# A change to a kernel

A Trainium2 kernel in Tile. Each change is traced through the code before it is run; then its result is given, and at the end why.

## The reference

~~~python
import numpy as np
def setup_inputs():
    batch, seq, dim = 32, 512, 1024
    return {
        "x": np.random.randn(batch, seq, dim).astype(np.float32),
        "divisor": float(dim),
    }
def reference(x: np.ndarray, divisor: float) -> np.ndarray:
    return (np.sum(x, axis=-1) / divisor).astype(np.float32)
import numpy as _np_drawn
_drawn = setup_inputs
def setup_inputs():
    _np_drawn.random.seed(247205658)
    return _drawn()
~~~

## The kernel

This version passes the check below.

~~~python
from contextlib import ExitStack
import concourse.bass as bass
import concourse.tile as tile
from concourse import bass_utils, mybir
from concourse._compat import with_exitstack
F32 = mybir.dt.float32
ADD = mybir.AluOpType.add
COPY = mybir.ActivationFunctionType.Copy
AX = mybir.AxisListType.X
SP = mybir.EngineType.SP
def start_loads_at_once(nc):
    first, body = nc.main_func.blocks[0], nc.main_func.blocks[1]
    loads = []
    for i in body.instructions:
        if i.engine == SP:
            if type(i).__name__ != "InstDMACopy" or (i.sync_info and i.sync_info.on_wait):
                break
            loads.append(i)
    names = {i.name for i in loads}
    assert names
    body.instructions = [i for i in body.instructions if i.name not in names]
    at = next(
        k for k, i in enumerate(first.instructions) if i.engine == SP and type(i).__name__ == "InstDrain"
    )
    first.instructions = first.instructions[:at] + loads + first.instructions[at:]
@with_exitstack
def kernel_body(
    ctx: ExitStack,
    tc: tile.TileContext,
    x: bass.AP,
    divisor: float,
    out: bass.AP,
):
    nc = tc.nc
    nc.at_finalize(start_loads_at_once)
    xf = x.flatten_outer_dims()
    N, D = xf.shape
    P = nc.NUM_PARTITIONS
    scale = 1.0 / float(divisor)
    J = N // P
    assert J * P == N
    F, L = 15, 16
    M = J - F - L
    W = M + L
    x_first = bass.AP(tensor=x.tensor, offset=0, ap=[[F * D, P], [D, F], [1, D]])
    x_main = bass.AP(tensor=x.tensor, offset=P * F * D, ap=[[W * D, P], [D, M], [1, D]])
    x_last = bass.AP(tensor=x.tensor, offset=P * F * D + M * D, ap=[[W * D, P], [D, L], [1, D]])
    o_first = bass.AP(tensor=out.tensor, offset=0, ap=[[F, P], [1, F]])
    o_main = bass.AP(tensor=out.tensor, offset=P * F, ap=[[W, P], [1, M]])
    o_last = bass.AP(tensor=out.tensor, offset=P * F + M, ap=[[W, P], [1, L]])
    def room(name, *shape):
        return nc.alloc_sbuf_tensor(name, [P, *shape], F32).ap()
    base = -(-nc.sbuf_base // 32) * 32
    room("pad", -base % 1024 // 4)
    assert nc.sbuf_base % 1024 == 0
    c = 512
    bulk = [room(f"bulk{i}", r, D) for i, r in enumerate((16, 16, 16))]
    pa = room("pa", D + c)
    pb = room("pb", D - c + 16)[:, : D - c + 2]
    res0 = room("res0", F)
    res = room("res", M)
    fin = room("fin", L)
    junk = [nc.alloc_psum_tensor(f"junk{i}", [P, D], F32).ap() for i in range(4)]
    loads = []
    sems = {}
    def sem(name):
        sems[name] = nc.alloc_semaphore(name)
        return sems[name]
    in_bulk = [sem(f"in_bulk{i}") for i in range(3)]
    in_pa, in_pb = (sem(f"in_{n}") for n in ("pa", "pb"))
    out_first, out_main = sem("out_first"), sem("out_main")
    dve, act, pool = sem("by_dve"), sem("by_act"), sem("by_pool")
    done = sem("done")
    landed = nc.alloc_semaphore("landed")
    n = 0
    main = [(2, 0)] + [(16, 0)] * 5 + [(15, 4)]
    first = [(15, 6)]
    last = [(10, 4), (4, 1)]
    assert sum(r for r, _ in first) == F
    assert sum(r for r, _ in main) == M and sum(r for r, _ in last) == L - 2
    for part, src, dst, by in (
        (main, x_main, res, 1.0), (first, x_first, res0, 1.0), (last, x_last, fin, scale)
    ):
        j = 0
        for rows, on_act in part:
            t, s, slot = bulk[n % 3][:, :rows, :], in_bulk[n % 3], n
            n += 1
            loads.append((t, s, src[:, j : j + rows, :], on_act, dst[:, j : j + rows], by, slot))
            j += rows
    for t, s, src, *_ in loads[:3]:
        i = nc.sync.dma_start(out=t, in_=src).then_inc(s, 16)
        tc.no_tile_sem_insts.add(i.ins.name)
    tc.close()
    tc.compile()
    done_dve, done_act = {}, {}
    d = a = 0
    for k, (t, s, src, on_act, dst, by, slot) in enumerate(loads):
        rows = t.shape[1]
        d += 1 if by == 1.0 else rows - on_act
        a += on_act
        done_dve[k], done_act[k] = d, a
    arrived, seen = [], {}
    for t, s, *_ in loads:
        seen[s.num] = seen.get(s.num, 0) + 16
        arrived.append(seen[s.num])
    for k, (t, s, src, on_act, dst, by, slot) in enumerate(loads):
        if k < 3:
            continue
        if slot is not None:
            nc.sync.wait_ge(dve, done_dve[k - 3])
            if done_act[k - 3]:
                nc.sync.wait_ge(act, done_act[k - 3])
            nc.sync.wait_ge(s, arrived[k] - 16)
        nc.sync.dma_start(out=t, in_=src).then_inc(s, 16)
    x_two = bass.AP(tensor=x.tensor, offset=x_last.offset + (L - 2) * D, ap=[[W * D, P], [1, 2 * D]])
    nc.sync.dma_start(out=pa, in_=x_two[:, : D + c]).then_inc(in_pa, 16)
    nc.sync.dma_start(out=pb[:, : D - c], in_=x_two[:, D + c :]).then_inc(in_pb, 16)
    nc.sync.wait_ge(pool, 2)
    nc.sync.dma_start(out=o_main, in_=res).then_inc(out_main, 16)
    nc.sync.wait_ge(pool, 3)
    nc.sync.dma_start(out=o_first, in_=res0).then_inc(out_first, 16)
    nc.gpsimd.memset(pb[:, D - c :], 0.0).then_inc(pool)
    k = len(main) - 1
    nc.gpsimd.wait_ge(dve, done_dve[k])
    nc.gpsimd.wait_ge(act, done_act[k])
    nc.gpsimd.tensor_scalar_mul(out=res, in0=res, scalar1=scale).then_inc(pool)
    k += len(first)
    nc.gpsimd.wait_ge(act, done_act[k])
    nc.gpsimd.wait_ge(dve, done_dve[k])
    nc.gpsimd.tensor_scalar_mul(out=res0, in0=res0, scalar1=scale).then_inc(pool)
    a = 0
    def row_on_act(src, by, dst, count):
        if a >= len(junk):
            nc.scalar.wait_ge(act, a - len(junk) + 1)
        nc.scalar.activation(junk[a % len(junk)], src, COPY, scale=by, accum_out=dst).then_inc(count)
    for k, (t, s, src, on_act, dst, by, slot) in enumerate(loads):
        rows = t.shape[1]
        for r in range(rows - on_act, rows):
            if r == rows - on_act:
                nc.scalar.wait_ge(s, arrived[k])
            row_on_act(t[:, r, :], by, dst[:, r : r + 1], act)
            a += 1
    nc.scalar.wait_ge(in_pa, 16)
    row_on_act(pa[:, :D], scale, fin[:, L - 2 : L - 1], done)
    def both_halves(dst, src, by):
        h = src.shape[-1] // 2
        return nc.vector.tensor_tensor_reduce(
            out=src[:, :h], in0=src[:, :h], in1=src[:, h:], scale=by, scalar=0.0,
            op0=ADD, op1=ADD, accum_out=dst,
        )
    for k, (t, s, src, on_act, dst, by, slot) in enumerate(loads):
        m = t.shape[1] - on_act
        nc.vector.wait_ge(s, arrived[k])
        if by == 1.0:
            nc.vector.reduce_sum(out=dst[:, :m], in_=t[:, :m, :], axis=AX).then_inc(dve)
        else:
            for r in range(m):
                both_halves(dst[:, r : r + 1], t[:, r, :], by).then_inc(dve)
    nc.vector.wait_ge(in_pa, 16)
    nc.vector.wait_ge(pool, 1)
    both_halves(pb[:, D - c : D - c + 1], pa[:, D:], 1.0).then_inc(dve)
    d += 1
    nc.vector.wait_ge(in_pb, 16)
    nc.vector.wait_ge(dve, d)
    both_halves(fin[:, L - 1 :], pb, scale).then_inc(done)
    nc.sync.wait_ge(done, 2)
    nc.sync.dma_start(out=o_last, in_=fin).then_inc(landed, 16)
    for s in (out_first, out_main):
        nc.sync.wait_ge(s, 16)
    ids = [s.num for s in sems.values()]
    assert max(ids) - min(ids) + 1 == len(ids)
    nc.sync.sem_clear(range(min(ids), max(ids) + 1))
    nc.sync.wait_ge(landed, 16).then_inc(landed, -16)
_INS = ['x', 'divisor']
_OUTS = [((32, 512), 'float32')]
_NUMBERS = {'divisor': 1024.0}
def kernel(**inputs):
    import numpy as _np
    import concourse.bacc as _bacc
    import concourse.tile as _tile
    from concourse import mybir as _mybir
    from concourse.bass_utils import run_bass_kernel_spmd as _run
    nc = _bacc.Bacc("TRN2", target_bir_lowering=False, num_devices=1)
    arrays, args = {}, []
    for name in _INS:
        if name in _NUMBERS:
            args.append(_NUMBERS[name])
            continue
        a = _np.ascontiguousarray(inputs[name])
        if a.dtype.kind in "iu":
            a = a.astype(_np.int64)
        arrays[f"in_{name}_dram"] = a
        args.append(nc.dram_tensor(f"in_{name}_dram", a.shape, _mybir.dt.from_np(a.dtype), kind="ExternalInput").ap())
    for i, (shape, dtype) in enumerate(_OUTS):
        dt = _mybir.dt.from_np(_np.dtype(dtype))
        args.append(nc.dram_tensor(f"out_{i}_dram", shape, dt, kind="ExternalOutput").ap())
    with _tile.TileContext(nc) as tc:
        kernel_body(tc, *args)
    r = _run(nc, [arrays], core_ids=[0])
    got = tuple(r.results[0][f"out_{i}_dram"] for i in range(len(_OUTS)))
    return got[0]
~~~

## The check

Each version is built for the chip and then run in the instruction-level simulator with its race detector on. The run must end, and the outputs must be finite and agree with the reference within bounds. A version can fail by a data race, a semaphore race, a deadlock, NaN or inf, wrong values, a read of memory that it has not written, or a refusal by the build. The simulator fills memory that was never written with NaN and refuses most reads of bytes that still belong to an earlier tile. Tile gives a tile its slot at its first write; tiles of one tag take their slots in the order in which the code first writes them, while other ready work may be reordered; a deadlock over slots is found when the kernel is built.

## Change 1, to the kernel above

~~~diff
--- before.py
+++ after.py
@@ -60,7 +60,8 @@
     res0 = room("res0", F)
     res = room("res", M)
     fin = room("fin", L)
-    junk = [nc.alloc_psum_tensor(f"junk{i}", [P, D], F32).ap() for i in range(4)]
+    junk = [nc.alloc_psum_tensor(f"junk{i}", [P, D], F32).ap() for i in range(3)]
+    warm = nc.alloc_psum_tensor("warm", [P, 512], F32).ap()
     loads = []
     sems = {}
     def sem(name):
@@ -142,6 +143,10 @@
             a += 1
     nc.scalar.wait_ge(in_pa, 16)
     row_on_act(pa[:, :D], scale, fin[:, L - 2 : L - 1], done)
+    one = nc.const_aps.tensor(1.0, (P, 512), F32)
+    nc.tensor.wait_ge(loads[-2][1], arrived[-2])
+    for _ in range(6):
+        nc.tensor.matmul(warm, lhsT=one[:, :P], rhs=one, start=True, stop=True)
     def both_halves(dst, src, by):
         h = src.shape[-1] // 2
         return nc.vector.tensor_tensor_reduce(
~~~

### Trace

1. The hunks, in order.
   - Hunk 1 cuts `junk` from four to three PSUM tensors of [128, 1024] fp32 and adds `warm`, [128, 512] fp32 in PSUM.
   - Hunk 2 adds PE code after ScalarE's last row: a constant view `one`, a wait on `loads[-2][1]`, and six matmuls into `warm`. None of them carries a `then_inc`.

2. PSUM space. One `junk` tensor is 4096 bytes per partition, so two banks; three take six banks. `warm` is 2048 bytes, one bank. The total is 7 of 8 banks (14 KiB of 16), less than the old 16 KiB. All earlier sizes are whole banks, so `warm` starts on a bank boundary and shares no bank with `junk`.

3. Does the three-deep rotation still protect `junk`? The guard is `nc.scalar.wait_ge(act, a - len(junk) + 1)`.
   - Trips a=0, 1, 2 take junk0 to junk2 with no wait.
   - Trip a=3 reuses junk0 and waits act >= 1, which trip 0 supplies.
   - Trip a=8 reuses junk2, last used by a=5, and waits act >= 6, the count after trip 5.
   - The ACT rows number 4+6+4+1 = 15, so the `in_pa` row runs at a=15, reuses junk0 from a=12 and waits act >= 13.
   
   `len(junk)` carries the change, and every reuse follows its previous writer.

4. Matmul operands. `one[:, :P]` is [128, 128] and `one` is [128, 512]; the output is [128, 512] fp32, exactly one bank, and both inputs have 128 partitions. PE reads SBUF and writes PSUM, and an fp32 matmul loads its own weights. `one` comes from the builder's constant pool; the code that fills that pool is not printed, so no fault is drawn from it. `one` has no reader other than PE.

5. Do the six writes to `warm` collide? All are PE matmuls on the full array with `start=True, stop=True`. The Trainium skill's PSUM page states that matmuls start and complete in program order, so the writes land in issue order. No ScalarE or VectorE instruction touches `warm`, and the values are never read.

6. Which value does PE wait for? `loads` holds 7 main, 1 first and 2 last entries, ten in all. `loads[-2]` is index 8, with 8 % 3 = 2, so the semaphore is `in_bulk2`. Loads 2, 5 and 8 increment it, giving arrived 16, 32, 48. The new line waits in_bulk2 >= 48. SP issues load 8 after waiting in_bulk2 >= 32, so 48 means all three have landed. The wait can be met, and no different mix of increments meets it early.

7. Is the wait ordered with the clear? At the end SP runs `nc.sync.sem_clear(range(min(ids), max(ids) + 1))`. `in_bulk` semaphores are made through `sem(...)`, so they are in that range. Everything SP waits for beforehand:
   - `done >= 2`: one increment from ScalarE's `in_pa` row, one from VectorE's last `both_halves`;
   - `pool >= 2` and `pool >= 3`: GpSimd;
   - `out_first` and `out_main` at 16: SP's own DMAs.
   
   PE increments none of these.

8. The old waiters for comparison. VectorE's and ScalarE's waits on in_bulk2 precede their `done` increments on their own queues; GpSimd's waits on `dve` and `act` precede its last `pool` increment; SP's own waits precede the clear in SP's stream. Each is therefore ahead of the clear. PE's wait has no such chain: the engines are unsynchronized, and nothing after `nc.tensor.wait_ge(loads[-2][1], arrived[-2])` reports back to SP.

9. Could timing close it? After load 8 lands there remain load 9, the pa and pb transfers and the output stores, so PE would normally see 48 long before the clear. That is time, not order. Were PE late, in_bulk2 would read 0 and the wait would never be met. A detector that follows ordering finds the wait and the clear unordered on every schedule.

10. Remaining places. `landed` is outside `sems`, so the contiguity assert over `ids` is undisturbed. `a` stays 15 through the PE code. `start_loads_at_once` moves only the leading SP loads, so PE code is untouched.

11. Weighing. Space, rotation, shapes and matmul order close. The one fault is PE's wait on in_bulk2, with no path to `sem_clear`. A hang is only possible on a very late PE, whereas the missing order is certain. The forecast is a semaphore race between the new wait and the final clear.

Verdict before the run: it fails with a semaphore race (chance of passing: 8 in 100).

### Result

The version failed with a semaphore race.

~~~text
SemaphoreRace: SP (I-199) clears semaphore 102:in_bulk2 from 48 to 0 and is not ordered after PE (I-156)'s wait for it >= 48, which this update can make false again: on hardware the wait may pass before that, after it, or never.
~~~

## Trying a fix

Step 8 found it: PE (I-156) is the new wait for `in_bulk2` >= 48, and SP (I-199) is the final `sem_clear` from 48 to 0. The repair needs a path from PE to SP: the last matmul increments `done`, and SP waits for 3.

~~~diff
--- before.py
+++ after.py
@@ -147,5 +147,6 @@
     nc.tensor.wait_ge(loads[-2][1], arrived[-2])
     for _ in range(6):
-        nc.tensor.matmul(warm, lhsT=one[:, :P], rhs=one, start=True, stop=True)
+        mm = nc.tensor.matmul(warm, lhsT=one[:, :P], rhs=one, start=True, stop=True)
+    mm.then_inc(done)
     def both_halves(dst, src, by):
         h = src.shape[-1] // 2
@@ -169,5 +170,5 @@
     nc.vector.wait_ge(dve, d)
     both_halves(fin[:, L - 1 :], pb, scale).then_inc(done)
-    nc.sync.wait_ge(done, 2)
+    nc.sync.wait_ge(done, 3)
     nc.sync.dma_start(out=o_last, in_=fin).then_inc(landed, 16)
     for s in (out_first, out_main):
~~~

PE's wait now precedes its sixth matmul, whose completion gives `done` its third increment; SP counts all three before the clear. ScalarE and VectorE supply one each, so 3 is reached exactly and no increment can trail the clear. PE waits only for load 8, which needs nothing from `done`, so no cycle arises. The remaining risk is a fault hidden behind the first, such as in the constant view. Chance of passing: 91 in 100.

The patched version passed the check.

The run confirms that `mm.then_inc(done)` with `nc.sync.wait_ge(done, 3)` closes the race, and no fault behind it showed; the patched version was not run on a chip. All six matmuls and `warm` stay. The patch adds more order than the clear needs: the `o_last` store, which reads only `fin`, now waits for PE too. A wait just before `sem_clear` on a semaphore that only PE increments would spare it; `done` cannot serve for both, because a count of 2 could then include PE's increment.

## Why change 1 failed

The deciding rule, that a clear must be ordered after every wait it can falsify, comes from the message. Before the change, each engine other than SP that waited on a cleared semaphore later made an increment that SP awaited ahead of the clear; SP's own waits precede the clear in its stream.

On a chip the engines are unsynchronized, as the Trainium skill's overview states, so a late PE would find 0 and hang. Load 9, the pa and pb transfers and the output stores usually leave ample time, so the harm is possible rather than certain (not run).

The trace in hindsight. Steps 6 to 8 decided it: arrived 48, the cleared range, and no increment from PE towards SP. Step 7's list of everything SP waits for is incomplete: SP also waits on `dve` and the `in_bulk` semaphores before loads 3 to 9, and on `act` before load 9. PE increments none of these either, so the conclusion stands.

The filling of `one` (step 4) rested on unprinted lines. The patched version reads the same `one` and keeps three `junk` tensors and `warm`, so the check accepts those operands and that rotation. Step 9's timing argument was rightly not taken as order, and the message confirms it.

To carry over. When a change adds a wait on a semaphore that is later cleared, check that the clear is ordered after that wait. Either the clearing engine makes the wait itself earlier in its stream, or something that follows the wait reports back, directly or through others, and the clearing engine waits for that report before the clear.
